# A change to a kernel

A Trainium2 kernel in Tile. Each change is traced through the code before it is run; then its result is given, and at the end why.

## The inputs

From the reference program:

~~~python
D_MODEL = 1024
BATCH = 1
SEQ = 1024
DEPTH = 1
GRID_W = 64
CTX_LEN = 256
N_HEADS = 8
N_KV_HEADS = 2
HEAD_DIM = 128
Q_GROUP = N_HEADS // N_KV_HEADS
ATTN_WIDTH = N_HEADS * HEAD_DIM
KV_WIDTH = N_KV_HEADS * HEAD_DIM
ROPE_AXIS_DIM = HEAD_DIM // 2
ROPE_THETA = 10000.0
Q_BLOCK = 128
D_HYENA = D_MODEL // 2
HYENA_ORDER = 2
FILTER_EMB_DIM = 33
FILTER_HIDDEN = 64
FILTER_INNER = 2
DECAY_TARGET = 1e-2
FAST_DECAY_PCT = 0.3
SLOW_DECAY_PCT = 1.5
N_BRANCHES = 2
D_FF = 2816
CONV_W = 3
RMS_EPS = 1e-6
PROJ_WIDTH = ATTN_WIDTH + 2 * KV_WIDTH + (HYENA_ORDER + 1) * D_HYENA + N_BRANCHES * D_MODEL
N_MOD = 6
kernel_name = 'hybrid_gqa_hyena_convffn_prefix_dit'
_first_inputs = setup_inputs
~~~

The reference program's inputs, by name, type and shape:

~~~text
x: float32 [1, 1024, 1024]
c: float32 [1, 1024]
ctx: float32 [1, 256, 1024]
c_ctx: float32 [1024]
w_mod: float32 [1, 1024, 6144]
b_mod: float32 [1, 6144]
norm1_w: float32 [1, 1024]
norm2_w: float32 [1, 1024]
w_in: float32 [1, 1024, 5120]
b_in: float32 [1, 5120]
q_norm_w: float32 [1, 128]
k_norm_w: float32 [1, 128]
hy_conv_w: float32 [1, 3, 1536]
hy_conv_b: float32 [1, 1536]
filt_w1: float32 [1, 33, 64]
filt_b1: float32 [1, 64]
filt_w_inner: float32 [1, 2, 64, 64]
filt_b_inner: float32 [1, 2, 64]
filt_freq: float32 [1, 64]
filt_w_out: float32 [1, 64, 2048]
hy_skip: float32 [1, 2, 512]
w_attn_out: float32 [1, 1024, 1024]
w_hy_out: float32 [1, 512, 1024]
w_o: float32 [1, 1024, 1024]
b_o: float32 [1, 1024]
w_up: float32 [1, 1024, 5632]
b_up: float32 [1, 5632]
ffn_conv_w: float32 [1, 3, 5632]
ffn_conv_b: float32 [1, 5632]
w_down: float32 [1, 2816, 1024]
b_down: float32 [1, 1024]
final_norm_w: float32 [1024]
~~~

## The kernel

This version passes the check below. Parts that the changes do not touch are left out, as marked.

~~~python
import math
import numpy as np
import concourse.bass as bass
import concourse.tile as tile
from concourse import mybir
from concourse.masks import make_identity
F32 = mybir.dt.float32
F32R = mybir.dt.float32r
AF = mybir.ActivationFunctionType
ALU = mybir.AluOpType
AX = mybir.AxisListType
PSUM = bass.MemoryType.PSUM
P = 128
D = 1024
L = 1024
LC = 256
KT = 8
NH = 8
HD = 128
NKEY = LC + L
DFF = 2816
NJ = DFF // P
EPS = 1e-6
# ... lines 24 to 26 left out
VCOLS = {}
# ... lines 28 to 32 left out
NV = _n
def cmat(v):
    return np.ascontiguousarray(np.asarray(v).reshape(-1, P).T)
def host_layout(i):
# ... lines 37 to 50 left out
    def chunks(w):
        k, n = w.shape
        return np.ascontiguousarray(
            w.reshape(k // 256, 2, P, n // 256, 256).transpose(3, 0, 2, 1, 4).reshape(n // 256, k // 256, P, 512))
# ... lines 55 to 57 left out
    def streams(v):
        return np.concatenate([v[..., 1024:1536], v[..., 0:512], v[..., 512:1024]], axis=-1)
# ... lines 60 to 67 left out
    def ag(v):
        return np.ascontiguousarray(v.reshape(v.shape[:-1] + (2, NJ, P)).swapaxes(-3, -2).reshape(v.shape))
# ... lines 70 to 108 left out
    cols = np.tile(np.arange(64), L // 64).astype(f)
# ... lines 110 to 141 left out
def build(tc, A, out, stop=99):
    nc = tc.nc
    V, S, G, T, SY = nc.vector, nc.scalar, nc.gpsimd, nc.tensor, nc.sync
    R = lambda t: t.bitcast(F32R)
    B32 = lambda t: t.bitcast(F32)
    ld, st = SY.dma_start, nc.scalar.dma_start
    def sub(out, a, b, eng=V):
        eng.tensor_tensor(out=out, in0=a, in1=b, op=ALU.subtract)
    def tt(out, a, b, op, eng=V):
        eng.tensor_tensor(out=out, in0=a, in1=b, op=op)
    def stt(out, a, s, b, op0=ALU.mult, op1=ALU.add, eng=V):
        eng.scalar_tensor_tensor(out=out, in0=a, scalar=s, in1=b, op0=op0, op1=op1)
    def mm3(o, lh, ll, rh, rl, start, stop, more=False):
        T.matmul(o, lh, rh, start=start, stop=False, skip_group_check=more)
        T.matmul(o, lh, rl, start=False, stop=False, skip_group_check=more)
        last_mm[0] = T.matmul(o, ll, rh, start=False, stop=stop, skip_group_check=more)
# ... lines 158 to 168 left out
    gp = tc.alloc_tile_pool(name="gp", bufs=1, reuse_waits="tile")
    ident = gp.tile([P, P], F32, name="ident")
    make_identity(nc, ident)
    vecs = gp.tile([P, NV], F32, name="vecs")
    ld(out=vecs, in_=A["vecs"])
    one = gp.tile([P, 1], F32, name="one")
    V.memset(one, 1.0)
    ones = gp.tile([P, 1], F32R, name="ones")
    S.copy(out=ones, in_=one)
    epst = gp.tile([P, 1], F32, name="epst")
    V.memset(epst, EPS)
    def vec(name, k=None, n=1):
        o, w = VCOLS[name]
        return vecs[:, o:o + w] if k is None else vecs[:, o + k:o + k + n]
    stat = tc.alloc_tile_pool(name="stat", bufs=3, reuse_waits="tile")
    def rsqrt(ss, n, dim, nm=None):
        v = stat.tile([P, n], F32, name="rs_v", tag=f"rs_v{n}")
        r = stat.tile([P, n], F32, name="rs_r", tag=nm or f"rs_r{n}", bufs=1 if nm else 3)
        u = stat.tile([P, n], F32, name="rs_u", tag=f"rs_u{n}")
        V.tensor_scalar(out=v, in0=ss, scalar1=1.0 / dim, scalar2=EPS, op0=ALU.mult, op1=ALU.add)
        S.activation(out=u, in_=ss, func=AF.Sqrt, scale=1.0 / dim, bias=epst)
        V.reciprocal(out=r, in_=u)
        tt(u, r, v, ALU.mult)
        stt(u, u, -0.5, r, ALU.mult, ALU.mult)
        stt(r, u, 1.5, r, ALU.add, ALU.mult)
        return r
    def conv_bias(n, b, w, cb, nm):
        cbias = gp.tile([P, n], F32, name=f"cbias_{nm}")
        edge = gp.tile([P, n, 2], F32, name=f"edge_{nm}")
        w0, w1, w2 = (w[:, k * n:(k + 1) * n] for k in range(3))
        tt(cbias, w0, w1, ALU.add)
        tt(cbias, cbias, w2, ALU.add)
        tt(cbias, cbias, b, ALU.mult)
        tt(cbias, cbias, cb, ALU.add)
        stt(edge[:, :, 0], w0, -1.0, b, ALU.mult, ALU.mult)
        stt(edge[:, :, 1], w2, -1.0, b, ALU.mult, ALU.mult)
        return cbias, edge
    hyc = conv_bias(12, vec("bg", 0, 12), vec("hyw"), vec("hyb"), "hy")
    ffc = conv_bias(44, vec("bup"), vec("fw"), vec("fb"), "ff")
    def dwconv(u, ps, w, n, m, cbias, edge):
        first = S.activation(out=u, in_=ps, func=AF.Identity, scale=w[:, n + m:n + m + 1], bias=cbias[:, m:m + 1])
        stt(u[:, 1:], ps[:, :L - 1], w[:, m:m + 1], u[:, 1:])
        stt(u[:, :L - 1], ps[:, 1:], w[:, 2 * n + m:2 * n + m + 1], u[:, :L - 1])
        tt(u[:, 0:L:L - 1], u[:, 0:L:L - 1], edge[:, m, :], ALU.add)
        return first
    pmm = tc.alloc_tile_pool(name="pmm", bufs=2, space=PSUM, reuse_waits="tile")
    ptr = tc.alloc_tile_pool(name="ptr", bufs=1, space=PSUM, reuse_waits="tile")
    pfh = tc.alloc_tile_pool(name="pfh", bufs=1, space=PSUM, reuse_waits="tile")
    pfk = tc.alloc_tile_pool(name="pfk", bufs=2, space=PSUM, reuse_waits="tile")
    tabp = tc.alloc_tile_pool(name="tabp", bufs=1, side="right", reuse_waits="tile")
    tfh = tabp.tile([P, 18, P], F32R, name="tfh")
    tfl = tabp.tile([P, 18, P], F32R, name="tfl")
    fp = tc.alloc_tile_pool(name="fp", bufs=1, side="right", reuse_waits="tile")
    HV = (slice(0, 64), slice(64, 128))
    hms = fp.tile([P, L], F32R, name="hms")
    wo = fp.tile([P, 2, 1024], F32, name="wo")
    fvec = fp.tile([P, 4], F32, name="fvec")
    hm = fp.tile([P, 512], F32, name="hm", tag="X", bufs=2)
    fwi = fp.tile([P, 192], F32, name="fwi", tag="dec0")
    fw1 = fp.tile([33, 64], F32, name="fw1", tag="dec1")
    kz = fp.tile([33, L], F32, name="kz", tag="z")
    wo_raw = fp.tile([P, 2, 1024], F32, name="wo_raw", tag="uv")
# ... lines 231 to 234 left out
    MAGIC = 12582912.0
    PI1 = 6.28125
    PI2 = float(np.float32(2 * math.pi - PI1))
    PIL = 3.1415925
    mlp = {}
    for layer in range(3):
        w = 512 if layer < 2 else L
        g = fp.tile([P, w], F32, name="g", tag="od")
        n = fp.tile([P, w], F32, name="n", tag="ev")
        ps = None
        for h, hv in enumerate(HV):
            if ps is None or layer == 2:
                ps = pfk.tile([P, 512], F32, name="fk", tag="fk")
# ... lines 248 to 263 left out
    hs = fp.tile([P, L], F32, name="hs", tag="z")
# ... lines 265 to 267 left out
    def wo_load():
        ld(out=wo_raw, in_=A["f_wo"].rearrange("p (a b) -> p a b", a=2))
        tt(wo[:, 0], wo_raw[:, 0], wo_raw[:, 1], ALU.add)
        sub(wo[:, 1], wo_raw[:, 0], wo_raw[:, 1])
    def fwd_tab(slot):
        o, n = (0, 4) if slot == 0 else (2 * slot + 2, 2)
        return [(tfh[:, o + k], tfl[:, o + k]) for k in range(n)]
    def dft16(pool, z, nx, neg=False):
        g, plus, minus = (-1, ALU.subtract, ALU.add) if neg else (1, ALU.add, ALU.subtract)
        uv = pool.tile([P, 2, 4, 256], F32, name="uv", tag="uv")
        ev = pool.tile([P, 4, 256], F32, name="ev", tag="ev")
        od = pool.tile([P, 8, 256], F32, name="od", tag="od")
        new = lambda: pool.tile([P, 2, 256], F32, name="X", tag="X", bufs=nx)
# ... lines 281 to 286 left out
        U, W = uv[:, 0], uv[:, 1]
# ... lines 288 to 292 left out
        X = new()
# ... lines 294 to 296 left out
        X = new()
# ... lines 298 to 301 left out
        X = new()
# ... lines 303 to 305 left out
        X = new()
# ... lines 307 to 313 left out
        X = new()
# ... lines 315 to 317 left out
        X = new()
# ... lines 319 to 323 left out
        X = new()
# ... lines 325 to 327 left out
        X = new()
# ... lines 329 to 331 left out
    def split(pool, X, bufs, nm="X", eng=V):
        h = pool.tile([P, 2, 256], F32R, name="Xh", tag=nm + "h", bufs=bufs)
        S.copy(out=h, in_=X)
        l = pool.tile([P, 2, 256], F32R, name="Xl", tag=nm + "l", bufs=bufs)
        sub(l, X, h, eng)
        return h, l
    decs = {}
    def filters():
        for half in range(2):
            for order in range(2):
                for kind in range(2):
                    z = fp.tile([P, 8, 256], F32, name="z", tag="z")
                    c0 = order * 512 + half * 256
                    wh = fp.tile([P, 256], F32R, name="woh", tag="woh")
                    S.copy(out=wh, in_=wo[:, kind, c0:c0 + 256])
                    wl = fp.tile([P, 256], F32R, name="wol", tag="wol")
                    sub(wl, wo[:, kind, c0:c0 + 256], wh)
                    for a2 in range(4):
                        if order == kind == 0:
                            decs[a2] = fp.tile([P, 2, 256], F32, name="dec", tag=f"dec{a2}")
                            ld(out=decs[a2], in_=A["k_dec"][half][:, a2 * 512:a2 * 512 + 512].rearrange(
                                "p (a c) -> p a c", a=2))
                        ps = pfh.tile([P, 2, 256], F32, name="fh", tag="fh")
# ... lines 355 to 359 left out
                    if kind == 0:
                        skip = fp.tile([1, 256], F32, name="skip", tag="ks", bufs=2)
# ... lines 362 to 364 left out
                    def forward(slot, Xh, Xl):
                        tb = fwd_tab(slot)
                        ps = pfk.tile([P, 2, 256], F32, name="fk", tag="fk")
# ... lines 368 to 373 left out
                        if slot == 0:
                            ks = fp.tile([P, 256], F32, name="ks", tag="ks", bufs=2)
                            S.copy(out=ks, in_=ps[:, 0])
                            if kind == 0:
# ... lines 378 to 380 left out
                                kd = fp.tile([P, 256], F32, name="ks", tag="ks", bufs=2)
# ... lines 382 to 387 left out
                        else:
                            ks = fp.tile([P, 256], F32, name="ks", tag="ks", bufs=2)
# ... lines 390 to 401 left out
    def background(n=1):
        for _ in range(n):
            if next(bg, "end") == "end":
                return
    sc = gp.tile([P, KT, 2], F32, name="sc")
    S.activation(out=sc, in_=vec("cc").rearrange("p (k s) -> p k s", s=2), func=AF.Silu)
    xp = tc.alloc_tile_pool(name="xp", bufs=3, side="right", reuse_waits="tile")
    hTh, hTl = {}, {}
    def hT_pool(h):
        pool = tc.alloc_tile_pool(name=f"hp{h}", bufs=1, reuse_waits="tile")
        hTh[h] = pool.tile([P, KT, 512], F32R, name=f"hTh{h}")
        hTl[h] = pool.tile([P, KT, 512], F32R, name=f"hTl{h}")
        return pool
    hps = [hT_pool(0)]
    wp = tc.alloc_tile_pool(name="wp", bufs=1, reuse_waits="tile")
    def raw_tile():
        return wp.tile([P, 512], F32, name="raw", tag="raw", bufs=3)
    def load_w(src, pool=None, eng=V, nraw=3, nhi=6):
        pl = pool or wp
        res = []
        for i in range(len(src) if isinstance(src, list) else src.shape[0]):
            if isinstance(src, list):
                raw = src[i]
            else:
                raw = pl.tile([P, 2, 256], F32, name="raw", tag="raw", bufs=nraw)
                ld(out=raw, in_=src[i].rearrange("p (k c) -> p k c", k=2))
            hi = pl.tile([P, 2, 256], F32R, name="whi", tag="whi", bufs=nhi)
            S.copy(out=hi, in_=raw)
            lo = pl.tile([P, 2, 256], F32R, name="wlo", tag="wlo", bufs=nhi)
# ... lines 431 to 434 left out
    stg = tc.alloc_tile_pool(name="stg", bufs=6, reuse_waits="tile")
    def x_load(src, t, pool):
        xt = pool.tile([P, D], F32, name="xt", tag="xt")
        ld(out=xt, in_=src[t * P:(t + 1) * P])
        return xt
    def norm_stat(xs, c0, nm):
        ss = stat.tile([P, 2], F32, name="ss", tag="ss2")
        for i in range(2):
            o = c0 % 512 + i * P
            S.activation(out=hTl[c0 // 512][:, :, o:o + P], in_=xs[i].rearrange("p (k c) -> p k c", k=KT),
                         func=AF.Square, accum_out=ss[:, i:i + 1])
        return rsqrt(ss, 2, D, nm)
    def fwd_tables(i):
        n = min(4, 18 - i)
        raw = raw_tile().rearrange("p (a b) -> p a b", b=P)
        ld(out=raw[:, :n], in_=A["k_fwd"][:, i * P:(i + n) * P].rearrange("p (a b) -> p a b", b=P))
        S.copy(out=tfh[:, i:i + n], in_=raw[:, :n])
        sub(tfl[:, i:i + n], raw[:, :n], tfh[:, i:i + n])
    mp = tc.alloc_tile_pool(name="mp", bufs=1, reuse_waits="tile")
    WMB, CTXK, BG0 = 5, 5, 4
    TABK = {3: (0,), 4: (1, 2), 5: (3, 4)}
    BGK, WOK = {5: 4}, 1
    rows = [pmm.tile([P, L], F32, name="mm", tag="mm") for _ in range(2)]
    for k in range(KT):
        for n in range(2):
            if n and k < 4:
                wm = stg.tile([P, 1024], F32, name="wm", tag="xt")
            else:
                wm = mp.tile([P, 1024], F32, name="wm", tag="wm", bufs=WMB)
# ... lines 464 to 483 left out
    mrow = [mp.tile([2, 1024], F32, name="mrow", tag="wm", bufs=WMB) for n in range(2)]
# ... lines 485 to 487 left out
    pm = ptr.tile([P, 512], F32, name="tr", tag="tr")
# ... lines 489 to 494 left out
    mod1 = gp.tile([P, 16, 2], F32, name="mod1")
# ... lines 496 to 501 left out
    hfp = tc.alloc_tile_pool(name="hfp", bufs=4, side="right", reuse_waits="tile")
    def norm_in(xs, r, s, c0, late=False):
# ... lines 504 to 506 left out
        for c0_ in range(0, KT, 2):
            if late:
                ps = ptr.tile([P, 2, 256], F32, name="tr", tag="tr")
            elif c0_ % 4 == 0:
                ps = pmm.tile([P, 4, 256], F32, name="mm", tag="mm")
            n = ps.shape[1]
            hf = hfp.tile([P, 2, 256], F32, name="hf", tag="hf")
# ... lines 514 to 525 left out
    def qk_pool(n):
        pool = tc.alloc_tile_pool(name="qk", bufs=1, side="right", reuse_waits="tile")
        qkn = pool.tile([P, n, P], F32, name="qkn")
        ld(out=qkn, in_=A["qkn"][2 - n:2].partition_broadcast(P))
        return pool, qkn, n
    nbrow = [1]
    def brow_load(pool, ci):
        b = pool.tile([P, 256], F32, name="brow", tag="brow", bufs=nbrow[0])
        ld(out=b, in_=A["b_qkv"][ci].partition_broadcast(P))
        return b
    def proj_tok(pool, w, cols, kind, ci, br, qkn, tabs, key0, tok0, nb, bgn=0):
        ps = pmm.tile([P, 4, 256], F32, name="mm", tag="mm")
# ... lines 538 to 545 left out
        def norm_rope(j):
            qr = pool.tile([P, 2, 2, P], F32, name="qr", tag="qr", bufs=nb)
# ... lines 548 to 553 left out
            ss = stat.tile([P, 4], F32, name="ss", tag="ss4")
            A_ = pool.tile([P, 2, 2, P], F32, name="ropeA", tag="A", bufs=nb)
# ... lines 556 to 564 left out
            else:
                t0 = tok0 // P + j
                B_ = pool.tile([P, 2, 2, P], F32, name="ropeB", tag="B")
# ... lines 568 to 572 left out
        def transposed(j, A_):
            tp = ptr.tile([P, 2, 2, P], F32, name="tr", tag="tr")
# ... lines 575 to 578 left out
            sh = pool.tile([P, 2, 256], F32, name="sth", tag="sth", bufs=nb)
# ... lines 580 to 602 left out
    xq = tc.alloc_tile_pool(name="xq", bufs=1, side="right", reuse_waits="tile")
# ... lines 604 to 616 left out
    hyp = tc.alloc_tile_pool(name="hyp", bufs=2, side="right", reuse_waits="tile")
    bcol = lambda m: vec("bg", m)
    def proj_ch(w, m2, bgn=0, hs=(0, 1), ps=None):
        ps = pmm.tile([P, L], F32, name="mm", tag="mm") if ps is None else ps
        for h in hs:
            cs = slice(512 * h, 512 * h + 512)
            for k in range(KT):
                hi, lo = w[k]
                mm3(ps[:, cs], hi[:, m2 * P:m2 * P + P], lo[:, m2 * P:m2 * P + P], hTh[h][:, k], hTl[h][:, k],
                    k == 0, k == KT - 1)
                if k % 4 == 3:
                    background(bgn)
        return ps
    def other_tables():
# ... lines 631 to 633 left out
        for src, dst, n in inv_r:
            raw = hyp.tile([P, 512], F32, name="traw", tag="traw", bufs=1)[:, 0:n * P]
            ld(out=raw, in_=src)
            hi = hyp.tile([P, 512], F32R, name="thi", tag="thi", bufs=1)[:, 0:n * P]
            S.copy(out=hi, in_=raw)
            lo = hyp.tile([P, 512], F32R, name="tlo", tag="tlo", bufs=1)[:, 0:n * P]
# ... lines 640 to 644 left out
    PACE = (4, 2, 3, 2, 3, 3)
    TABM = range(2, 12)
    hyq = []
    hy_st = {}
    def hy_post(m, ps):
        if m % 2 == 0:
            hy_st[m // 2] = hyp.tile([P, 8, 256], F32, name="hst", tag="hst", bufs=1)
        hs = hy_st[m // 2]
        u = hyp.tile([P, L], F32, name="u", tag="u")
        conv = dwconv(u, ps, vec("hyw"), 12, m, *hyc)
        def tail():
            for a4 in range(2):
                tp = ptr.tile([P, 4, P], F32, name="tr", tag="tr")
                for a in range(4):
                    T.transpose(tp[:, a], u[:, (4 * a4 + a) * P:(4 * a4 + a + 1) * P], ident)
                S.copy(out=hs[:, 4 * a4:4 * a4 + 4, (m % 2) * P:(m % 2) * P + P], in_=tp)
            if m % 2 == 1:
                st(out=hy_d[m // 4, (m // 2) % 2], in_=hs)
# ... lines 663 to 686 left out
    cp = tc.alloc_tile_pool(name="cp", bufs=1, reuse_waits="tile")
    pz = tc.alloc_tile_pool(name="pz", bufs=2, space=PSUM, reuse_waits="tile")
    pv = tc.alloc_tile_pool(name="pv", bufs=1, space=PSUM, reuse_waits="tile")
    ptr = tc.alloc_tile_pool(name="ptr2", bufs=1, space=PSUM, reuse_waits="tile")
    class ZBlocks:
        def __init__(self, Vt):
            self.b = Vt.rearrange("p s k c -> p (s k) c")
        def __getitem__(self, key):
            a = key[1]
            if isinstance(a, int):
                return self.b[:, (0, 10, 12, 14, 1, 11, 13, 15)[a]]
            if (a.start, a.stop, a.step) == (1, 4, None):
                return self.b[:, 10:16:2]
            assert (a.start, a.stop, a.step) == (7, 4, -1)
            return self.b[:, 15:10:-2]
    zview = ZBlocks
    def zio(Vt):
        b = Vt.rearrange("p s k c -> p (s k) c")
        return ((slice(0, 5, 4), b[:, 0:2]), (slice(1, 4), b[:, 10:16:2]), (slice(5, 8), b[:, 11:16:2]))
    def idft16(Vt, z, gate, after=None):
        sd = cp.tile([P, 8, 256], F32, name="sd", tag="od")
# ... lines 708 to 713 left out
        t = cp.tile([P, 8, 256], F32, name="t", tag="uv")
# ... lines 715 to 729 left out
        al = cp.tile([P, 4, 256], F32, name="al", tag="ev")
        be = t[:, 4:7]
# ... lines 732 to 751 left out
        for k, (src, dst) in enumerate(((slice(0, 5, 4), z.b[:, 0:2]), (slice(1, 3), z.b[:, 10:13:2]),
                                        (slice(3, 6, 2), z.b[:, 14:10:-3]), (slice(6, 8), z.b[:, 13:16:2]))):
            tag, nb = ("X", 3) if k < 3 else ("ka", 1)
            gt = cp.tile([P, 2, 256], F32, name="gt", tag=tag, bufs=nb)
# ... lines 756 to 758 left out
    def longconv():
        Vt = cp.tile([P, 8, 2, 256], F32, name="Vt", tag="Vt")
        z = zview(Vt)
        first = Vt[:, 1:5].rearrange("p s k c -> p (s k) c")
        def load_v(half):
            for g in range(2):
                ld(out=first[:, 4 * g:4 * g + 4], in_=hy_d[0, half, :, 4 * g:4 * g + 4])
        load_v(0)
        for half in range(2):
            for order in range(2):
                X_, Z_, Y_, K_ = {}, {}, {}, {}
                def tables(slot, which):
                    nm = 4 if slot == 0 else 3
                    t_ = cp.tile([P, 2, 4, P], F32R, name=which, tag=which, bufs=2)
                    f0 = 0 if slot == 0 else 4 + 3 * (slot - 1)
                    src = fwd_d[:, :, f0:f0 + nm] if which == "ft" else inv_d[:, slot, :, 0:nm]
                    ld(out=B32(t_[:, :, :nm]), in_=src)
                    return [(t_[:, 0, k], t_[:, 1, k]) for k in range(4)]
                def forward(slot):
                    tb = tables(slot, "ft")
                    kt = cp.tile([P, 2, 256], F32, name="kt", tag="kt", bufs=2)
                    if slot == 0:
                        ld(out=kt, in_=k_d[order, half, :, 0:2])
                        k2 = cp.tile([P, 1, 256], F32, name="k2", tag="k2")
# ... lines 783 to 787 left out
                    zp = pz.tile([P, 2, 256], F32, name="zp", tag="zp")
# ... lines 789 to 794 left out
                def product(slot):
                    zp, (kt, k2) = Z_.pop(slot), K_.pop(slot)
                    a_ = cp.tile([P, 2, 256], F32, name="ka", tag="ka")
                    Y = cp.tile([P, 2, 256], F32, name="X", tag="X", bufs=3)
                    if slot == 0:
                        tt(Y, zp, kt, ALU.mult)
                    else:
                        tt(Y, zp, kt[:, 0:1].to_broadcast([P, 2, 256]), ALU.mult)
                    tt(a_, zp, k2.to_broadcast([P, 2, 256]), ALU.mult)
                    sub(Y[:, 0], Y[:, 0], a_[:, 1])
                    tt(Y[:, 1], Y[:, 1], a_[:, 0], ALU.add)
                    Y_[slot] = split(cp, Y, 2, "Y")
                def inverse(slot):
                    tv = tables(slot, "it")
                    Yh, Yl = Y_.pop(slot)
                    vp = pv.tile([P, 2, 256], F32, name="vp", tag="vp")
                    m = ((0, 0), (1, 1), (2, 0), (3, 1)) if slot == 0 else ((0, 0), (1, 1), (0, 1), (2, 0))
                    for j in range(2):
                        for k in range(2):
                            t_, y_ = m[2 * j + k]
                            mm3(vp[:, j], *tv[t_], Yh[:, y_], Yl[:, y_], k == 0, k == 1)
                    S.copy(out=Vt[:, slot], in_=vp)
                gen = dft16(cp, z if order else first, 3)
                order_ = []
                for step in range(11):
# ... lines 820 to 824 left out
                    for lag, fn in ((1, forward), (2, product), (3, inverse)):
                        if 0 <= step - lag < 8:
                            fn(order_[step - lag])
                            yield
                yield from idft16(Vt, z, hy_d[1 + order, half], (lambda: load_v(1)) if order > half else None)
            for src, dst in zio(Vt):
                ld(out=z_d[half, :, src], in_=dst)
# ... lines 832 to 834 left out
    def rope_tables(which):
        tabs = []
        for k in range(2):
            t_ = qk.tile([P, 8, P], F32, name="rope", tag=f"rope{k}")
            ld(out=t_, in_=A["k_rope"][k].rearrange("p (t d) -> p t d", t=8))
            tt(t_, t_, qkn[:, which:which + 1, :].to_broadcast([P, 8, P]), ALU.mult)
            tabs.append(t_)
        return tabs
    sgpool = [cp, 2]
    def gate_chunk(ci, behind=(0, 0)):
        w = load_w(A["w_in"][12 + ci])
        for m2 in range(2):
# ... lines 847 to 849 left out
            for h in range(2):
                sg = sgpool[0].tile([P, 512], F32, name="sg", tag="sg", bufs=sgpool[1])
# ... lines 852 to 857 left out
    def drain(n=100):
        while steps and n:
            steps.pop(0)()
            n -= 1
    def qkv_chunk(ci, tabs):
        w = load_w(A["w_in"][ci])
        br = brow_load(qk, ci)
        for g in range(2):
            t0 = 512 * g
            new = proj_tok(qk, w, [t0 + P * i for i in range(4)], ("k", "v", "q", "q", "q", "q")[ci], ci, br, qkn,
                           tabs, LC + t0, t0, 2, 2)
            drain()
            steps.extend(new)
# ... lines 871 to 881 left out
    kq = tc.alloc_tile_pool(name="kq", bufs=1, side="right", reuse_waits="tile")
    pte = tc.alloc_tile_pool(name="pte", bufs=4, side="right", reuse_waits="tile")
    ap = tc.alloc_tile_pool(name="ap", bufs=1, side="right", reuse_waits="tile")
    pS = tc.alloc_tile_pool(name="pS0", bufs=4, space=PSUM, reuse_waits="tile")
    vv = [ap.tile([P, 10, 256], F32R, name=f"v{k}") for k in range(2)]
    def parts(dst, src, stage, eng=V):
        ld(out=stage, in_=src)
        S.copy(out=dst[0], in_=stage)
        sub(dst[1], stage, dst[0], eng)
    def load_q(h, stage, eng=G):
        q = [kq.tile([P, L], F32R, name="qT", tag=f"qT{k}", bufs=2) for k in range(2)]
        parts(q, qT_d[h // 2][h % 2], stage, eng)
        return q
    def pt_tile(odd=1):
        return (ap if odd else pte).tile([P, NKEY], F32, name="Pt", tag="Pt", bufs=4)
    q = load_q(0, pt_tile()[:, 0:L], V)
    kT = [[kq.tile([P, NKEY], F32R, name=f"kT{g}{k}") for k in range(2)] for g in range(2)]
# ... lines 899 to 903 left out
    KS = ((1024, 256), (0, 512), (512, 512))
    def scores(q, g, qt, sm, Pt):
        mx = stat.tile([P, 4], F32, name="mx", tag="mx")
        qs = slice(qt * P, qt * P + P)
        sps = []
        for j, (o, n) in enumerate(KS):
            s = pS.tile([P, 512], F32, name="s", tag="s")
            mm3(s[:, :n], q[0][:, qs], q[1][:, qs], kT[g][0][:, o:o + n], kT[g][1][:, o:o + n], True, True)
            V.tensor_reduce(out=mx[:, j:j + 1], in_=s[:, :n], axis=AX.X, op=ALU.max)
            sps.append(s)
        V.tensor_reduce(out=mx[:, 3:4], in_=mx[:, 0:3], axis=AX.X, op=ALU.max)
        V.tensor_scalar(out=mx[:, 3:4], in0=mx[:, 3:4], scalar1=-1.0, scalar2=None, op0=ALU.mult)
# ... lines 916 to 919 left out
    class Item:
        def __init__(self, n, q):
            self.n, self.q, self.h, self.hf = n, q, n // 2, n % 2
            self.Pt = []
            self.sm = stat.tile([P, 4, 4], F32, name="sm", tag="sm")
        def score(self):
            i = len(self.Pt)
            self.Pt.append(pt_tile(self.hf))
            scores(self.q, self.h // 4, 4 * self.hf + i, self.sm[:, i], self.Pt[i])
            if i == 3:
                rc = stat.tile([P, 4], F32, name="rc", tag="rc")
                V.tensor_reduce(out=rc, in_=self.sm[:, :, 0:3], axis=AX.X, op=ALU.add)
                V.reciprocal(out=rc, in_=rc)
                ld(out=rd_d[self.n].rearrange("i p -> p i"), in_=rc)
    sgpool[:] = tc.alloc_tile_pool(name="sg7", bufs=1, side="right", reuse_waits="tile"), 4
# ... lines 935 to 939 left out
    op = tc.alloc_tile_pool(name="op", bufs=1, reuse_waits="tile")
    oTh = op.tile([P, NH, L], F32R, name="oTh")
    oTl = op.tile([P, NH, L], F32R, name="oTl")
    sgp = tc.alloc_tile_pool(name="sgp", bufs=3, reuse_waits="tile")
    zts = []
    ap2 = tc.alloc_tile_pool(name="ap2", bufs=1, reuse_waits="tile")
    pS = tc.alloc_tile_pool(name="pS", bufs=5, space=PSUM, reuse_waits="tile")
    pT = tc.alloc_tile_pool(name="pT", bufs=2, space=PSUM, reuse_waits="tile")
    pO = tc.alloc_tile_pool(name="pO", bufs=1, space=PSUM, reuse_waits="tile")
    def finish(n, ou):
        os = slice(512 * (n % 2), 512 * (n % 2) + 512)
        rb = ap2.tile([P, 512], F32, name="rb", tag="rb", bufs=1)
        ld(out=rb, in_=rd_d[n].rearrange("i p -> (i p)").partition_broadcast(P))
        tt(ou, ou, rb, ALU.mult, G)
        S.copy(out=oTh[:, n // 2, os], in_=ou)
        return G.tensor_tensor(out=oTl[:, n // 2, os], in0=ou, in1=oTh[:, n // 2, os], op=ALU.subtract)
    ZT = [(half, a4) for a4 in range(2) for half in range(2)]
    def z_load(half, a4):
        zt = sgp.tile([P, 4, 256], F32, name="zt", tag="sg")
        ld(out=zt, in_=z_d[half][:, 4 * a4:4 * a4 + 4])
        return zt
    KH = NJ // 2
    ws_d = tc.dram_tile([4, KH, P, 512], F32, name="ws_d")
    wds = []
    def weights_load(k):
        wds[:] = [sgp.tile([P, 2, 512], F32, name="wd", tag="sg") for _ in range(2)]
        for i, (n_, k_) in enumerate(((0, k), (1, k), (1, KH + k), (0, KH + k))):
            ld(out=wds[i // 2][:, i % 2], in_=A["w_down"][n_, k_])
    def weight_sums(k, after):
        t1, t3, t2, t4 = (wds[i // 2][:, i % 2] for i in range(4))
        with tc.issue_after(after.ins):
            sub(t1, t3, t1, G)
        sub(t3, t2, t3, G)
        sub(t2, t2, t1, G)
        sub(t4, t4, t2, G)
        for n_, t_ in enumerate((t1, t2, t3, t4)):
            ld(out=ws_d[n_, k], in_=t_)
    late = None
    for n in range(16):
        cur, g = item.Pt, item.h // 4
        nxt = None
        if n < 15:
            if (n + 1) % 2 == 0:
                q = load_q((n + 1) // 2, sgp.tile([P, L], F32, name="qf", tag="th", bufs=2))
            nxt = Item(n + 1, q)
        o_ps = pO.tile([P, 512], F32, name="o", tag="o")
        pend = []
        def av(kt, th, tl):
            mm3(o_ps, vv[0][:, kt, g * P:g * P + P], vv[1][:, kt, g * P:g * P + P], th, tl, kt == 0, kt == 9)
        for kt in range(10):
            tp = pT.tile([P, 512], F32, name="tp", tag="tp")
            for i in range(4):
                T.transpose(tp[:, i * P:i * P + P], cur[i][:, kt * P:kt * P + P], ident)
            th = ap2.tile([P, 512], F32R, name="PTh", tag="PTh", bufs=4)
            S.copy(out=th, in_=tp)
            tl = ap2.tile([P, 512], F32R, name="PTl", tag="PTl", bufs=4)
            sub(tl, tp, th)
            pend.append((kt, th, tl))
            if len(pend) > 2:
                av(*pend.pop(0))
            if kt in (1, 3, 5, 7) and nxt:
                nxt.score()
            if kt == 1 and 1 <= n <= KH:
                weights_load(n - 1)
            if kt == 7 and late:
                last_ = finish(*late)
                if n <= KH:
                    weight_sums(n - 1, last_)
        while pend:
            av(*pend.pop(0))
        ou = ap2.tile([P, 512], F32, name="ou", tag="ou", bufs=2)
        S.copy(out=ou, in_=o_ps)
        late = (n, ou)
        item = nxt
        if n == 12:
            zts = [z_load(*i) for i in ZT[:3]]
            raw_hy = sgp.tile([P, 2, 2, 256], F32, name="raw_hy", tag="th", bufs=2)
# ... lines 1017 to 1021 left out
    wp = tc.alloc_tile_pool(name="wp2", bufs=1, side="right", reuse_waits="tile")
    mp = tc.alloc_tile_pool(name="mp2", bufs=1, reuse_waits="tile")
    zp_ = tc.alloc_tile_pool(name="hyT", bufs=1, side="right", reuse_waits="tile")
    ptr = tc.alloc_tile_pool(name="ptr2", bufs=2, space=PSUM, reuse_waits="tile")
    pmm = tc.alloc_tile_pool(name="pmm2", bufs=3, space=PSUM, reuse_waits="tile")
    sums = []
    def row_out():
        j, n, acc = sums.pop()
        ps = ptr.tile([P, 512], F32, name="tr", tag="tr")
        ah = mp.tile([P, 512], F32R, name="ah", tag="ah", bufs=1)
        S.copy(out=ah, in_=acc)
        al = mp.tile([P, 512], F32R, name="al", tag="al", bufs=1)
# ... lines 1034 to 1037 left out
        row = mp.tile([1, 512], F32, name="row", tag="row", bufs=2)
# ... lines 1039 to 1041 left out
    def mod2():
        for j in (2, 0, 1, 3):
            for n in range(2):
                acc = mp.tile([P, 512], F32, name="acc", tag="acc", bufs=2)
                for k in range(KT):
                    raw = mp.tile([P, 512], F32, name="wm", tag="wm", bufs=3)
# ... lines 1048 to 1054 left out
                    if k == 3 and sums:
                        row_out()
                sums.append((j, n, acc))
                yield
    bg = mod2()
    zp2 = tc.alloc_tile_pool(name="hyT2", bufs=1, side="right", reuse_waits="tile")
    hyh = [zp_.tile([P, 4, 512], F32R, name=f"hyh{h}") for h in range(2)]
    hyl = [z.tile([P, 4, 512], F32R, name="hyl") for z in (zp_, zp2)]
    def z_tile(j):
        half, a4 = ZT[j]
        zt = zts[j] if j < 3 else z_load(half, a4)
        for c2 in range(2):
            c = 2 * half + c2
            tp = ptr.tile([P, 512], F32, name="tr", tag="tr")
            for a in range(4):
                T.transpose(tp[:, a * P:a * P + P], zt[:, a, c2 * P:c2 * P + P], ident)
            S.copy(out=hyh[a4][:, c], in_=tp)
            sub(hyl[a4][:, c], tp, hyh[a4][:, c])
    def branch(w, m2, kt, rh, rl, hs=(0, 1), ps=None):
        ps = pmm.tile([P, L], F32, name="mm", tag="mm") if ps is None else ps
        for h in hs:
            cs = slice(512 * h, 512 * h + 512)
            for k in range(kt):
                hi, lo = w[k]
                mm3(ps[:, cs], hi[:, m2 * P:m2 * P + P], lo[:, m2 * P:m2 * P + P], rh[h][:, k], rl[h][:, k],
                    k == 0, k == kt - 1)
        return ps
    for ci in range(4):
# ... lines 1083 to 1089 left out
        for m2 in range(2):
            m = 2 * ci + m2
            ps = branch(w, m2, 4, hyh, hyl, (1,), first[m2]) if ci == 0 else branch(w, m2, 4, hyh, hyl)
            sg = sgp.tile([P, L], F32, name="sg", tag="sg")
# ... lines 1094 to 1100 left out
    mh = tc.alloc_tile_pool(name="mh", bufs=1, side="right", reuse_waits="tile")
    def half_pair(h):
        return [mh.tile([P, KT, 512], F32R, name=f"m{h}{k}", tag=f"m{h}{k}") for k in "hl"]
    mix = [half_pair(0), half_pair(1)]
    for ci in range(4):
        w = load_w(A["w_attn"][ci], wp, nraw=5)
        for m2 in range(2):
            m = 2 * ci + m2
            ps = branch(w, m2, 8, *[[o[:, :, 512 * h:512 * h + 512] for h in range(2)] for o in (oTh, oTl)])
            sg = sgp.tile([P, L], F32, name="sg", tag="sg")
            ld(out=sg, in_=sg_d[m])
            S.activation(out=sg, in_=sg, func=AF.Sigmoid)
            th = sgp.tile([P, L], F32, name="th", tag="th", bufs=2)
# ... lines 1114 to 1128 left out
    yp1 = tc.alloc_tile_pool(name="yp1", bufs=1, reuse_waits="tile")
    hf0p = tc.alloc_tile_pool(name="hf0p", bufs=1, reuse_waits="tile")
    yp0 = tc.alloc_tile_pool(name="yp0", bufs=1, reuse_waits="tile")
    Yh = [pl.tile([P, 4, D], F32, name="Yt") for pl in (yp0, yp1)]
    Yt = [Yh[t // 4][:, t % 4] for t in range(8)]
    xo = tc.alloc_tile_pool(name="xo", bufs=1, reuse_waits="tile")
    mp = tc.alloc_tile_pool(name="mp3", bufs=1, reuse_waits="tile")
    pmm.release()
    ptr.release()
    pw = tc.alloc_tile_pool(name="pw", bufs=6, space=PSUM, reuse_waits="tile")
    ptr = tc.alloc_tile_pool(name="ptr3", bufs=2, space=PSUM, reuse_waits="tile")
    def brow(src, pool, bufs=2):
        t_ = pool.tile([P, D], F32, name="brow", tag="brow", bufs=bufs)
        ld(out=t_, in_=src.partition_broadcast(P))
        return t_
    def half_block(src, wide=None):
        raw = wp.tile([P, 512], F32, name="raw", tag="raw", bufs=5)
        ld(out=raw, in_=src)
        return raw
    def halves_of(raw, eng=V):
        hi = wp.tile([P, 512], F32R, name="whi", tag="whi", bufs=6)
        S.copy(out=hi, in_=raw)
        lo = wp.tile([P, 512], F32R, name="wlo", tag="wlo", bufs=6)
        sub(lo, raw, hi, eng)
        return hi, lo
# ... lines 1154 to 1161 left out
    def wo_get(half, n, k):
        i = wo_blocks.index((half, n, k))
        for b_ in wo_blocks[i:i + 5]:
            if b_ not in wo_raw_:
                wo_raw_[b_] = half_block(A["w_o"][b_[1], b_[2]])
        for b_ in wo_blocks[i:i + 3]:
            if b_ not in wo_ready:
                wo_ready[b_] = halves_of(wo_raw_[b_])
        return wo_ready[half, n, k]
    def wo_part(half, n, behind):
        cs = slice(512 * n, 512 * n + 512)
        mhi, mlo = mix[half]
        pss = [pw.tile([P, 512], F32, name="w", tag="w") for _ in range(4)]
        def step(i, k):
            mm3(pss[i], mhi[:, k, i * P:i * P + P], mlo[:, k, i * P:i * P + P], *wo_get(half, n, k),
                k == 0, k == KT - 1)
        for ks in ((0, 1), (2,), (3,), (4,), (5,), (6, 7)):
            for k in ks:
                wo_get(half, n, k)
            for i in range(4):
                for k in ks:
                    step(i, k)
                if 7 in ks:
                    t = 4 * half + i
                    tm = xo.tile([P, 512], F32, name="tm", tag="tm", bufs=2)
# ... lines 1187 to 1190 left out
                    else:
                        if i == 0:
                            ss[half] = stat.tile([P, 4], F32, name="ss", tag="ss4")
                        junk = xo.tile([P, D], F32, name="junk", tag="junk", bufs=1)
                        S.activation(out=junk, in_=Yt[t], func=AF.Square, accum_out=ss[half][:, i:i + 1])
                        ld(out=y_d[t], in_=Yt[t])
            for f in behind.get(ks[0], ()):
                f()
    bgs = lambda n: lambda: background(n)
    wo_part(0, 0, {k: (bgs(1),) for k in (0, 2, 3)})
    wo_part(0, 1, {0: (row_out,), 2: (bgs(1),), 3: (bgs(1),), 4: (bgs(1),)})
    mod2v = gp.tile([P, 2, 8], F32, name="mod2v")
    ld(out=mod2v, in_=m2_d[0:2].rearrange("j (m p) -> p j m", p=P))
    stt(mod2v[:, 0], mod2v[:, 0], 1.0, vec("norm2"), ALU.add, ALU.mult)
    def norm2_rows(half):
        r = rsqrt(ss[half], 4, D)
        for i in range(4):
            y = Yt[4 * half + i]
            V.tensor_scalar(out=y, in0=y, scalar1=r[:, i:i + 1], scalar2=None, op0=ALU.mult)
    def h2_tile(half, c, tp, hf, eng):
        for i in range(4):
            T.transpose(tp[:, i * P:i * P + P], Yt[4 * half + i][:, c * P:c * P + P], ident)
        a_, b_ = mod2v[:, 0, c:c + 1], mod2v[:, 1, c:c + 1]
        if eng is S:
            S.activation(out=hf, in_=tp, func=AF.Identity, scale=a_, bias=b_)
        else:
            V.tensor_scalar(out=hf, in0=tp, scalar1=a_, scalar2=b_, op0=ALU.mult, op1=ALU.add)
    def to_parts(dst, src, eng=V):
        S.copy(out=dst[0], in_=src)
        sub(dst[1], src, dst[0], eng)
    hf0 = hf0p.tile([P, KT, 512], F32, name="hf0")
    B1 = []
    def first_rows():
        norm2_rows(0)
        B1.extend(half_pair(0))
    def first_tile(c):
        h2_tile(0, c, ptr.tile([P, 512], F32, name="tr", tag="tr"), hf0[:, c], S if c % 2 else V)
        to_parts([b_[:, c] for b_ in B1], hf0[:, c])
    ft_ = lambda *cs: [lambda c=c: first_tile(c) for c in cs]
    wo_part(1, 0, {0: (bgs(1),), 2: [first_rows, bgs(1)], 3: ft_(0) + [bgs(1)], 4: ft_(1, 2), 5: ft_(3)})
    wo_part(1, 1, {0: ft_(4), 2: ft_(5), 3: ft_(6), 4: ft_(7) + [row_out]})
# ... lines 1232 to 1235 left out
    mt = tc.alloc_tile_pool(name="mt", bufs=1, side="right", reuse_waits="tile")
    T2, T3, T4 = [[mt.tile([P, 4, 512], F32R, name=f"T{n}{k}") for k in "hl"] for n in (2, 3, 4)]
    cpool = tc.alloc_tile_pool(name="cpool", bufs=1, side="right", reuse_waits="tile")
    tmp = tc.alloc_tile_pool(name="tmp", bufs=1, reuse_waits="tile")
    pa = tc.alloc_tile_pool(name="pa", bufs=4, space=PSUM, reuse_waits="tile")
    fw_ = None
    ET = mybir.EngineType
    fixed = tc.manual_schedule(engines={ET.PE, ET.Activation, ET.DVE, ET.Pool})
    fixed.__enter__()
    def second_tiles(c, late):
        hf = [tmp.tile([P, 512], F32, name="hf1", tag=f"hf1{k}", bufs=1) for k in range(2)]
        for k, eng in ((0, S), (1, V)):
            h2_tile(1, c + 4 * k, pa.tile([P, 512], F32, name="b", tag="b"), hf[k], eng)
        new = lambda: tmp.tile([P, 512], F32, name="t", tag="t", bufs=3)
# ... lines 1250 to 1254 left out
        them = [([b_[:, c] for b_ in d], t_) for d, t_ in ((T2, t2), (T3, t3), (T1, t1), (T4, t4), (B22, hf[1]))]
# ... lines 1256 to 1259 left out
    AHEAD = 4
    second = lambda c: ("T", c)
    seq = [(1, 0), (1, 1), (2, 0), second(0), (2, 1), second(1), (1, 2), second(2), (1, 3), second(3),
           (2, 2), (2, 3)]
    for j in range(NJ):
        more = j + AHEAD < NJ
        early = {18: [(), (8, 0), (8, 1)], 19: [(8, 2), (8, 3)], 20: [(8, 4)], 21: [(8, 5)]}.get(j, [])
        seq += [(6, j), (7, j)] + [(1, j + AHEAD)] * more + early[:1] + [(5, j), (4, j)] + [(2, j + AHEAD)] * more + early[1:] + [(3, j)]
    seq += [(9, 4), (9, 5)]
    seq = [s for s in seq if s]
    prods = [s for s in seq if s[0] != "T"]
    raws, sums_, wts, early = {}, {}, {}, {}
    X = [None] * 4
    A11, A21, A22, A12 = range(4)
    def fetch(p, j):
        if p == 9 or p == 8 and j < 4:
            raws[p, j] = half_block(act_d[0, j]), half_block(A["w_down"][0, j])
        for b_ in {1: (A11,), 2: (A12,), 6: (A21, A22, A11), 3: (A12,)}.get(p, ()):
            raws[p, j, b_] = half_block(A["w_up"][j, b_])
    def prepare(p, j):
        new = lambda: cpool.tile([P, 512], F32, name="wsum", tag="wsum", bufs=3)
        src = None
        if p >= 8:
            if p == 8 and j >= 4:
                return lambda: None
            if p == 8:
                parts_ = [[b_[:, 2 * j + n] for b_ in B1] for n in range(2)]
            else:
                parts_ = [[wp.tile([P, 512], F32R, name=t_, tag=t_, bufs=6) for t_ in ("whi", "wlo")] for n in range(2)]
            early[j] = [*parts_[0], *parts_[1]]
            r_ = raws.pop((p, j))
            for d, src in zip(parts_, r_):
                S.copy(out=d[0], in_=src)
            def lows():
                for d, src in zip(parts_, r_):
                    sub(d[1], src, d[0])
            return lows
        if p == 6:
            r21, r22, r11 = (raws[6, j, b_] for b_ in (A21, A22, A11))
            s1, s2, s3 = new(), new(), new()
            tt(s1, r21, r22, ALU.add)
            sub(s2, s1, r11)
            sub(s3, r11, r21)
            sums_[j] = s1, s2, s3
            src = s2
        elif p == 7:
            src = sums_[j][2]
        elif p == 5:
            src = sums_[j][0]
        elif p == 4:
            src = raws.pop((6, j, A22))
        elif p == 3:
            src = fw_.tile([P, 512], F32, name="wsum4", tag="wsum4", bufs=1)
            sub(src, raws.pop((3, j, A12)), sums_.pop(j)[1])
        else:
            src = raws.pop((p, j, A11 if p == 1 else A12))
        hi = wp.tile([P, 512], F32R, name="whi", tag="whi", bufs=6)
        S.copy(out=hi, in_=src)
        lo = wp.tile([P, 512], F32R, name="wlo", tag="wlo", bufs=6)
        wts[p, j] = hi, lo
        return lambda: sub(lo, src, hi)
    done_f = done_p = 0
    def fetch_to(i):
        nonlocal done_f
        while done_f < min(len(prods), i):
            fetch(*prods[done_f])
            done_f += 1
    def ahead(i):
        nonlocal done_p
        fetch_to(i + 3)
        low = []
        while done_p < min(len(prods), i):
            low.append(prepare(*prods[done_p]))
            done_p += 1
        return low
    def reach(n):
        c = 0
        while n < len(prods) and c < LA:
            c += prods[n][0] != 8
            n += 1
        return n
    cw, (cbias, edge) = vec("fw"), ffc
    def conv(c, m, tag):
        u = fw_.tile([P, L], F32, name=tag, tag=tag, bufs=2)
        S.activation(out=u, in_=c, func=AF.Identity, scale=cw[:, 44 + m:45 + m], bias=cbias[:, m:m + 1])
        def taps():
            stt(u[:, 1:], c[:, :L - 1], cw[:, m:m + 1], u[:, 1:])
            stt(u[:, :L - 1], c[:, 1:], cw[:, 88 + m:89 + m], u[:, :L - 1])
            tt(u[:, 0:L:L - 1], u[:, 0:L:L - 1], edge[:, m, :], ALU.add)
        return u, taps
    banks, cp1, st_ = {}, {}, {}
    LOW, HIGH = slice(0, 512), slice(512, 1024)
    def down_mm(ps, i, k, parts_, start, stop, more=False):
        ah, al, bh, bl = parts_
        mm3(ps, ah[:, i * P:i * P + P], al[:, i * P:i * P + P], bh, bl, start, stop, more)
    def product(p, j):
        if p >= 8:
            for i, ks in {(8, 0): ((0, (0,)),), (8, 1): ((0, (1,)),), (8, 2): ((0, (2,)), (1, (0, 1, 2))),
                          (8, 3): ((0, (3,)), (1, (3,))), (8, 4): ((2, (0, 1, 2, 3)),),
                          (8, 5): ((3, (0, 1, 2, 3)),)}.get((p, j), [(i, (j,)) for i in range(4)]):
                for k in ks:
                    if k == 0:
                        X[i] = pa.tile([P, 512], F32, name="b1", tag="b1")
                    down_mm(X[i], i, k, early[k], k == 0, False)
            return
        th, tl = {1: [b_[:, 0:4] for b_ in B1], 2: [b_[:, 4:8] for b_ in B1], 3: B22, 4: T4, 5: T1, 6: T2,
                  7: T3}[p]
        key = {2: 1, 4: 7, 3: 5}.get(p, p)
        if key == p:
            banks[key, j] = pa.tile([P, 512], F32, name="b1" if p == 1 else "b", tag="b1" if p == 1 else "b")
        ps = banks[key, j]
        wh, wl = wts.pop((p, j))
        for k in range(4):
            ks = slice(k * P, k * P + P)
            mm3(ps, wh[:, ks], wl[:, ks], th[:, k], tl[:, k], k == 0 and key == p, k == 3, key != p)
    def behind(p, j):
        if p >= 8:
            return
        ps = banks[{2: 1, 4: 7, 3: 5}.get(p, p), j]
        if p == 1:
            cp1[j] = cpool.tile([P, 512], F32, name="c1", tag="c1", bufs=4)
            S.copy(out=cp1[j], in_=ps)
        elif p == 6:
            u2 = fw_.tile([P, 512], F32, name="u2", tag="u2", bufs=2)
            tt(u2, cp1.pop(j), ps, ALU.add)
            ca, cg = (fw_.tile([P, L], F32, name=n, tag=n, bufs=2) for n in ("ca", "cg"))
            S.copy(out=ca[:, LOW], in_=banks[1, j])
            st_[j] = ca, cg, u2
        elif p == 7:
            u3 = fw_.tile([P, 512], F32, name="u3", tag="u3", bufs=2)
            tt(u3, st_[j][2], ps, ALU.add)
            st_[j] += (u3,)
        elif p == 5:
            tt(st_[j][1][:, HIGH], st_[j][3], ps, ALU.add)
        elif p == 4:
            cg = st_[j][1]
            tt(cg[:, LOW], st_[j][2], ps, ALU.add)
            ug, taps = conv(cg, 2 * j + 1, "ug")
            st_[j] += (ug,)
            later(1, taps)
        elif p == 3:
            ca, _, u2, _, ug = st_.pop(j)
            tt(ca[:, HIGH], u2, ps, ALU.add)
            ua, taps = conv(ca, 2 * j, "ua")
            later(1, taps)
            later(2, lambda: S.activation(out=ua, in_=ua, func=AF.Gelu_apprx_tanh))
            later(3, lambda: tt(ug, ua, ug, ALU.mult))
            def store():
                for h in range(2):
                    ld(out=act_d[h, j], in_=ug[:, 512 * h:512 * h + 512])
            later(3, store)
    todo = []
    later = lambda n, f: todo.append([n, f])
    def due():
        for x in [x for x in todo if x[0] <= 0]:
            todo.remove(x)
            x[1]()
        for x in todo:
            x[0] -= 1
    LA = 4
# ... lines 1420 to 1423 left out
    for s in seq:
# ... lines 1425 to 1427 left out
        if s == (6, 0):
            for pl in (tmp, hf0p, yp1):
                pl.release()
            fw_ = tc.alloc_tile_pool(name="fw_", bufs=1, reuse_waits="tile")
# ... lines 1432 to 1436 left out
        low = ahead(reach(n_))
# ... lines 1438 to 1451 left out
    dp = tc.alloc_tile_pool(name="dp", bufs=1, side="right", reuse_waits="tile")
    units = [(0, 1), (2, 3), (4, 5), (6, 7), (8, 9), (10,)]
    NU = len(units)
    big = lambda tag, n: dp.tile([P, 2, 512], F32, name=tag, tag=tag, bufs=n)
    part_tiles = lambda: [dp.tile([P, 2, 512], F32R, name=t_, tag=t_, bufs=4) for t_ in ("ah", "al", "bh", "bl")]
    first_parts = [part_tiles()]
    new_f = lambda: big("ff", 8)
    new_raw = lambda: big("raw", 8)
    ff, ring, parts = [None] * NU, {}, {}
    raw0 = []
    for u in (3, 4, 5):
        ff[u] = new_f()
        raw0.append(new_f() if u < 5 else new_raw())
    for u in range(3):
        ff[u] = new_f()
    rr = [big("rr", NU) for _ in range(NU)]
    steps = [(p, u) for p in (1, 5, 6, 3, 7, 2, 4) for u in range(NU)][3:]
    def block(dst, m, u, k0=0):
        k, n = k0 + units[u][0], len(units[u])
        ld(out=dst[:, :n], in_=m[k:k + n].rearrange("k p f -> p k f"))
        return dst
    a_blk = lambda dst, th, kh, u: block(dst, act_d[th], u, KH * kh)
    b_blk = lambda dst, kh, nh, u: block(dst, A["w_down"][nh], u, KH * kh)
    t_blk = lambda dst, n, u: block(dst, ws_d[n - 1], u)
    def fetch_unit(s):
        if s >= len(steps):
            return
        p, u = steps[s]
        if p == 1:
            ring[s] = a_blk(ff[u], 0, 0, u), b_blk(raw0.pop(0), 0, 0, u)
            return
        if p == 5:
# ... lines 1484 to 1495 left out
    def prepare_unit(s):
# ... lines 1497 to 1499 left out
        n = len(units[u])
        c = lambda t_: t_[:, :n]
        a_, b_ = ring.pop(s)
        if p == 5:
            tt(c(rr[u]), c(rr[u]), c(a_), ALU.add)
# ... lines 1505 to 1508 left out
        elif p in (3, 7):
            sub(c(a_), c(a_), c(rr[u]))
        ah, al, bh, bl = first_parts.pop() if first_parts else part_tiles()
        S.copy(out=c(bh), in_=c(b_))
        S.copy(out=c(ah), in_=c(a_))
# ... lines 1514 to 1517 left out
    def gate(t, c, src):
        cs = (LOW, HIGH)[c]
        tt(src, src, rowt["g2"][:, cs], ALU.mult)
        tt(yt[t][:, cs], yt[t][:, cs], src, ALU.add)
    def y_load(t):
        yt[t] = new_f().rearrange("p a b -> p (a b)")
        ld(out=yt[t], in_=y_d[t])
    def y_bias(t):
        tt(yt[t], yt[t], rowt["bd"], ALU.add)
    half_tm = lambda: ep.tile([P, 512], F32, name="tm", tag="tm", bufs=4)
    def square(t, c):
        S.activation(out=half_tm(), in_=yt[t][:, (LOW, HIGH)[c]], func=AF.Square,
                     accum_out=s2[t // 4][:, t % 4, c:c + 1])
    def scale(t, r):
        for cs in (LOW, HIGH) if t == 7 else [slice(0, D)]:
            stt(yt[t][:, cs], yt[t][:, cs], r, rowt["fnw"][:, cs], ALU.mult, ALU.mult)
            ld(out=out[t * P:t * P + P, cs], in_=yt[t][:, cs])
    def norm(h, i, n):
        ss = s2[h][:, i:i + n, 0]
        tt(ss, ss, s2[h][:, i:i + n, 1], ALU.add)
        return rsqrt(ss, n, D)
    Y = [None] * 4
# ... lines 1540 to 1547 left out
    prepare_unit(2)
    while todo:
        due()
    fw_.release()
    ep = tc.alloc_tile_pool(name="ep", bufs=1, reuse_waits="tile")
    s2 = [ep.tile([P, 4, 2], F32, name="s2", tag="s2", bufs=2) for _ in range(2)]
    e_tile = lambda nm: ep.tile([P, 512], F32, name=nm, tag=nm, bufs=4)
    new_banks = lambda: [pa.tile([P, 512], F32, name="b", tag="b") for _ in range(4)]
    for s, (p, u) in enumerate(steps):
# ... lines 1557 to 1562 left out
        def mms(s_, i):
            for n, k in enumerate(units[steps[s_][1]]):
                down_mm(bank[i], i, k, [x[:, n] for x in parts[s_]], new and n == 0, k == KH - 1, p in (6, 3, 7, 4))
# ... lines 1566 to 1577 left out
        if u == NU - 1 and p in (1, 5, 6):
            to, nm, src = {1: (e1, "e1", X), 5: (e5, "e5", Y), 6: (u2_, "u2", X)}[p]
            for i in range(4):
                to.append(e_tile(nm))
                S.copy(out=to[i], in_=src[i])
        if (p, u) == (6, 0):
# ... lines 1584 to 1627 left out
def kernel(**inputs):
    import concourse.bacc as bacc
    from concourse.bass_utils import run_bass_kernel_spmd
    nc = bacc.Bacc("TRN2", target_bir_lowering=False, num_devices=1)
    arrays = host_layout(inputs)
    aps = {n: nc.dram_tensor(n, a.shape, F32, kind="ExternalInput").ap() for n, a in arrays.items()}
    out = nc.dram_tensor("out", (L, D), F32, kind="ExternalOutput").ap()
    with tile.TileContext(nc) as tc:
        build(tc, aps, out)
    r = run_bass_kernel_spmd(nc, [arrays], core_ids=[0])
    return r.results[0]["out"].reshape(1, L, D)
~~~

## The check

Each version is built for the chip and then run in the instruction-level simulator with its race detector on. The run must end, and the outputs must be finite and agree with the reference within bounds. A version can fail by a data race, a semaphore race, a deadlock, NaN or inf, wrong values, a read of memory that it has not written, or a refusal by the build. The simulator fills memory that was never written with NaN and refuses most reads of bytes that still belong to an earlier tile. Tile gives a tile its slot at its first write; tiles of one tag take their slots in the order in which the code first writes them, while other ready work may be reordered; a deadlock over slots is found when the kernel is built.

## Change 1, to the kernel above

~~~diff
--- before.py
+++ after.py
@@ -1293,7 +1293,7 @@
             def lows():
                 for d, src in zip(parts_, r_):
                     sub(d[1], src, d[0])
-            return lows
+            return (lambda: later(1, lows)) if p == 8 else lows
         if p == 6:
             r21, r22, r11 = (raws[6, j, b_] for b_ in (A21, A22, A11))
             s1, s2, s3 = new(), new(), new()
~~~

### Trace

1. The diff has one hunk, in `prepare(p, j)`, branch `p >= 8`. For p == 8 it returns `lambda: later(1, lows)` in place of `lows`. The `S.copy` of the high halves stays put. Only the two `sub(d[1], src, d[0])` move. They write slices 2j and 2j+1 of the low B1 tile, and read the high slices and two `raw` tiles (pool `wp`, tag "raw", bufs=5). p == 9 still returns `lows`.

2. Names and types: `later` is bound after `prepare` is defined but before the loop calls it, so the closure resolves. `lows` takes no arguments, and `due()` calls `x[1]()`. The operands are unchanged and VectorE-legal. `j`, `parts_` and `r_` are locals of one call, so no late binding arises.

3. Is `lows` still traced before the matmuls that read it? For j=18 the product order is (6,18),(7,18),(5,18),(4,18),(8,0),(8,1),(3,18). `reach` stops after four entries that are not p == 8. From (6,18) it stops after (4,18). From (7,18) it passes (8,0),(8,1) and ends after (3,18). With the start at the current product, both are prepared at step (7,18). `later(1, ...)` takes one `due` to reach 0 and runs in the next. If `due` follows `low`, that is step (5,18); if it precedes `ahead`, step (4,18). Both precede product (8,0). The loop body is partly left out, but either placement closes this question.

4. Do later entries have the same room? (8,2) is prepared from start (8,0), five products ahead of its use. (8,3) is prepared from (7,19), four ahead. (8,4) and (8,5) have j >= 4 and return an empty lambda, so they only register an empty `later`-free call: for them `prepare` returns before the changed line. Stale B1 data is not read.

5. Is B1 still needed by an older reader? (1,21) and (2,21) belong to j=17, and the high copies already came after them. Moving the low writes later only widens that distance.

6. What holds the raw tiles? Fetch counts from `fetch`: (8,0) takes b1, b2; (8,1) takes c1, c2; (3,18) takes d; (6,19) takes e1, e2, e3 (A21, A22, A11). Each `half_block` is one of the 5 "raw" slots. The A22 tile of j=18 is popped by `prepare(4,18)` one step earlier, and its low runs with that step's `low` list.

7. Step starting at (7,18), after the change: `prepare` handles (8,0), (8,1), (3,18). Tiles b1, b2, c1, c2, d fill exactly five slots. `sub(src, raws.pop((3, j, A12)), ...)` reads d at once, so d is released. The four others still have a reader to come, namely the deferred `lows`. Before the change these readers were in `low` and belonged to this step.

8. Next step, starting at (5,18): `reach` counts (5,18),(4,18),(3,18),(6,19), so `ahead` calls `prepare(6,19)`. It issues immediately `tt(s1, r21, r22, ALU.add)` on VectorE, reading e1 and e2, then `sub(s2, s1, r11)`, reading e3. Live tiles: b1, b2, c1, c2 plus e1 make five. Tile e2 has no slot until a deferred `lows` has run.

9. Could the deferred subs be placed ahead of that `tt`? Registration is at step (7,18) with count 1. With `due` after `ahead`, the first call only decrements and the second comes after `prepare(6,19)`. With `due` before `ahead`, the call in step (5,18) only decrements. In both placements the subs follow the `tt` in code.

10. Could VectorE run them out of code order? `tc.manual_schedule(engines={ET.PE, ET.Activation, ET.DVE, ET.Pool})` fixes DVE to the written order. The Trainium skill's PSUM page also calls the VectorE queue strict FIFO. The loads run on SY, outside that set, but reordering loads frees no slot.

11. The cycle is: `tt(s1, ...)` waits for the load of e2; that load waits for a raw slot; the slot waits for the sub of (8,0) or (8,1); that sub stands behind `tt(s1, ...)` on DVE. Shifting the start of `reach` by one product moves both steps alike. The omitted loop lines could alter LA, which is the remaining doubt.

12. Weighing: data order into the early down products holds, and operands are legal. The slot cycle at (6,19) is met on every schedule with five raw slots and fixed DVE order, and would appear when slots are assigned at build. The forecast is a deadlock.

Verdict before the run: it deadlocks (chance of passing: 9 in 100).

### Result

The version deadlocked.

~~~text
DeadlockException: Deadlock detected!
Tile raw_17522 (needed by I-17523, InstDMACopy from kernel.py::1146) is waiting for a slot of tag 'raw' (without tag= or offset=, a tile's tag is its name) of pool 'wp2' (bufs=5); all of that tag's slots are held by raw_17452, raw_17454, raw_17475, raw_17477, raw_17520.
If the tiles on a line above must be live at the same time, raise bufs= for their tag or give some of them another tag.
  line 1635, in kernel: with tile.TileContext(nc) as tc:
~~~

## Trying a fix

Steps 8 and 11 found it: raw_17522 is the A22 load of (6,19); raw_17520 is its A21, and the four older holders feed the deferred `lows`. A repair must place those subs before `prepare(6,19)` on DVE, in the next `ahead`, with five buffers kept.

~~~diff
--- before.py
+++ after.py
@@ -1294,5 +1294,5 @@
                 for d, src in zip(parts_, r_):
                     sub(d[1], src, d[0])
-            return (lambda: later(1, lows)) if p == 8 else lows
+            return (lambda: held_lows.append(lows)) if p == 8 else lows
         if p == 6:
             r21, r22, r11 = (raws[6, j, b_] for b_ in (A21, A22, A11))
@@ -1319,4 +1319,5 @@
         wts[p, j] = hi, lo
         return lambda: sub(lo, src, hi)
+    held_lows = []
     done_f = done_p = 0
     def fetch_to(i):
@@ -1328,4 +1329,6 @@
         nonlocal done_p
         fetch_to(i + 3)
+        while held_lows:
+            held_lows.pop(0)()
         low = []
         while done_p < min(len(prods), i):
~~~

The low subs still leave their own step, but the next `ahead` issues them before any `prepare`, so four raw slots free before `tt(s1, ...)`. The same holds for (8,3) before (6,20). Each early product comes later than that flush. A printed loop line calls `ahead`, likely at every product, and the left-out ones likely run `low` in the same step; if they do not, a deadlock or a missing write could remain. Chance of passing: 88 in 100.

The patched version passed the check.

The pass confirms that flushing before `prepare` breaks the cycle; the patched version was not run on a chip. The patch cures the fault for the check. It gives up the `later` count and delays the subs less; by how much, the left-out loop lines decide. "A repair must" is too strong: seven raw slots would hold four deferred plus three new tiles, if space allows (untested). At (8,3) the flush frees two slots, not four. The forecast guessed at left-out loop lines.

## Why change 1 failed

The rule comes from the code: `wp2` has five "raw" slots, and `tc.manual_schedule` holds DVE in written order, so a deferred last read must not stand behind an instruction that needs the slot it frees. In the first kernel `lows` was returned undelayed and so ran with its own step's low list, before the next step prepared anything. The loop lines that run that list are left out; the first kernel's pass fits this order.

On a chip. The build stops while the instructions are being ordered, so no program exists and nothing reaches a chip.

The trace in hindsight. Step 8 decided it, with steps 9 to 11 closing the cycle. The recounts of `reach` from (6,18), (7,18), (5,18), (8,0) and (7,19) agree with `seq` and LA = 4. Steps 3 and 9 rested on the unseen place of `due` and tried two placements, with one call a step; step 11 left open whether omitted lines change LA. The message, five holders and one waiter in `wp2`, bears out the deadlock, though it does not show where `due` stands.

To carry over. When the last read of a loaded tile is deferred in a kernel with a fixed engine order, count the tag's slots over the next loads. Then check whether the deferred read is written behind an instruction on the same engine that waits, directly or through other work, for one of those slots.
